# A change to a kernel

A Trainium2 kernel in raw Bass. Each change is traced through the code before it is run; then its result is given, and at the end why.

## The inputs

From the reference program:

~~~python
D_MODEL = 1024
BATCH = 1
SEQ = 256
DEPTH = 1
DEC_BATCH = 8
DEC_SEQ = 4
PAST_LEN = 2048
PAGE_SIZE = 128
HEAD_DIM = 64
NSA_HEADS = 8
NSA_KV_HEADS = 2
NSA_GROUP = NSA_HEADS // NSA_KV_HEADS
CMP_BLOCK = 32
CMP_STRIDE = 16
CMP_HIDDEN = 2 * HEAD_DIM
SEL_BLOCK = 64
N_SEL = 16
WINDOW = 512
FOX_HEADS = 8
D_FF = 3 * D_MODEL
CONV_W = 3
Q_BLOCK = 128
SEL_Q_BLOCK = 32
D_QA = NSA_HEADS * HEAD_DIM
D_KVA = NSA_KV_HEADS * HEAD_DIM
D_FOX = FOX_HEADS * HEAD_DIM
IN_SIZES = (D_QA, D_KVA, D_KVA, D_KVA, D_KVA, D_KVA, D_KVA, 3 * NSA_HEADS, D_FOX, D_FOX, D_FOX, FOX_HEADS, D_MODEL, D_MODEL)
D_IN = sum(IN_SIZES)
ATTN_SCALE = HEAD_DIM ** -0.5
FORGET_BIAS = 3.0
FORCED_SCORE = 1e6
NEG_INF = -1e30
TINY = 1e-30
EPS = 1e-6
kernel_name = 'nsa_fox_parallel_convffn_step'
~~~

The reference program's inputs, by name, type and shape:

~~~text
x_prompt: float32 [1, 256, 1024]
x_sample: float32 [8, 4, 1024]
cache_cmp_k: float32 [1, 160, 128, 2, 64]
cache_cmp_v: float32 [1, 160, 128, 2, 64]
cache_sel_k: float32 [1, 160, 128, 2, 64]
cache_sel_v: float32 [1, 160, 128, 2, 64]
cache_fox_k: float32 [1, 160, 128, 8, 64]
cache_fox_v: float32 [1, 160, 128, 8, 64]
cache_fox_logf: float32 [1, 160, 128, 8]
state_win_k: float32 [1, 8, 512, 2, 64]
state_win_v: float32 [1, 8, 512, 2, 64]
state_ffn_conv: float32 [1, 8, 2, 3072]
page_table: int32 [8, 16]
norm_attn_g: float32 [1, 1024]
w_in: float32 [1, 1024, 4896]
b_forget: float32 [1, 8]
q_norm_a_g: float32 [1, 64]
k_norm_cmp_g: float32 [1, 64]
k_norm_sel_g: float32 [1, 64]
k_norm_win_g: float32 [1, 64]
cmp_pe_k: float32 [1, 32, 64]
cmp_w1_k: float32 [1, 32, 64, 128]
cmp_b1_k: float32 [1, 128]
cmp_w2_k: float32 [1, 128, 64]
cmp_pe_v: float32 [1, 32, 64]
cmp_w1_v: float32 [1, 32, 64, 128]
cmp_b1_v: float32 [1, 128]
cmp_w2_v: float32 [1, 128, 64]
q_norm_b_g: float32 [1, 64]
k_norm_b_g: float32 [1, 64]
w_o_a: float32 [1, 512, 1024]
w_o_b: float32 [1, 512, 1024]
w_out: float32 [1, 1024, 1024]
norm_ffn_g: float32 [1, 1024]
w_up: float32 [1, 1024, 3072]
w_gate: float32 [1, 1024, 3072]
conv_w: float32 [1, 3, 3072]
conv_b: float32 [1, 3072]
w_down: float32 [1, 3072, 1024]
~~~

## The kernel

This version passes the check below. Parts that the changes do not touch are left out, as marked.

~~~python
from contextlib import ExitStack, contextmanager
import numpy as np
import concourse.bass as bass
from concourse import mybir
F32 = mybir.dt.float32
F32R = mybir.dt.float32r
I32 = mybir.dt.int32
U32 = mybir.dt.uint32
ALU = mybir.AluOpType
ACT = mybir.ActivationFunctionType
AX = mybir.AxisListType
P = 128
D = 1024
KD = D // P
SEQ = 256
QT = SEQ // P
DB, DS = 8, 4
NS = DB * DS
# ... lines 19 to 21 left out
HD = 64
NH = 8
NG = 2
NR = NH // NG
KVW = NG * HD
FW = NH * HD
CS = 16
NCH = PAST // CS
PCH = SEQ // CS
CH = 2 * HD
# ... lines 32 to 34 left out
FF = 3 * D
# ... lines 36 to 43 left out
(O_QA, O_CK, O_CV, O_SK, O_SV, O_WK, O_WV, O_NG, O_FQ, O_FK, O_FV, O_FF, O_GA, O_GB, D_IN) = np.cumsum(
    [0, FW, KVW, KVW, KVW, KVW, KVW, KVW, 3 * NH, FW, FW, FW, NH, D, D]).tolist()
ZW = O_GA
ZC = 356
# ... lines 48 to 56 left out
def shape_constants():
# ... lines 58 to 77 left out
    for half in range(2):
# ... lines 79 to 100 left out
    tok = np.zeros((P, 2, P), f)
    cum = np.zeros((P, 2, P), f)
    for half in range(2):
# ... lines 104 to 119 left out
        self.eng, self.state, self.sem = eng, state, sem
# ... lines 121 to 138 left out
class Core:
    def __init__(self, nc, ctx, dram):
        self.nc, self.ctx, self.d = nc, ctx, dram
# ... lines 142 to 144 left out
    def sem(self, name):
        if self.own is None:
            return self.ctx.enter_context(self.nc.semaphore(name))
        self.own.append(self.nc.alloc_semaphore(name=name))
        return self.own[-1]
    @contextmanager
    def stage(self):
# ... lines 152 to 155 left out
        self.nc.all_engine_barrier()
# ... lines 157 to 162 stand in the diff
        at = 0
        for name in CONST_GROUPS[group]:
            self.views[name] = t[:, at:at + self.widths[name]]
            at += self.widths[name]
        return lambda e: e.dma_start(t[:, :], src).then_inc(loaded, 16)
    def k(self, name):
        return self.views[name]
    def chain(self, eng, name):
        return Chain(eng, self.link_state[name], self.link_sem[name])
def split_high(nc, high, x):
    return nc.scalar.activation(high, x, ACT.Copy)
def split_low(nc, low, x, high):
    return nc.vector.tensor_tensor(low, x, high.bitcast(F32), ALU.subtract)
def product(nc, out, lhs, rhs, start, stop, **kw):
    (lh, ll), (rh, rl) = lhs, rhs
    nc.tensor.matmul(out, lh, rh, start=start, stop=False, **kw)
    nc.tensor.matmul(out, lh, rl, start=False, stop=False, **kw)
    return nc.tensor.matmul(out, ll, rh, start=False, stop=stop, **kw)
def bcast(ap, axis, n):
    a = ap.unsqueeze(axis)
    shape = list(a.shape)
    shape[axis] = n
# ... lines 185 to 187 left out
def stage_tokens(c, w, w_loaded):
    nc, d = c.nc, c.d
    with c.stage() as ctx:
        x = c.sb("x_rows", [P, 3, D], ctx=ctx)
        xn = c.sb("xn_rows", [P, 3, D], ctx=ctx)
        gain = c.sb("attn_gain", [P, D], ctx=ctx)
        ss = c.sb("x_sumsq", [P, 3], ctx=ctx)
# ... lines 195 to 198 left out
        rows = [P, P, NS]
# ... lines 200 to 259 left out
def stage_project(c, z, w, w_loaded):
    nc, d = c.nc, c.d
    with c.stage() as ctx:
# ... lines 263 to 265 left out
        high, low = c.sem("w_in_high_ready"), c.sem("w_in_low_ready")
# ... lines 267 to 269 left out
        first = lambda i: isinstance(i, int)
# ... lines 271 to 310 left out
                nc.tensor.matmul(c.ps[6 + n % 2][0:NS, 0:ZC], c.k("fold"), part[:, n * ZC:(n + 1) * ZC], start=True, stop=True).then_inc(folded, 1)
# ... lines 312 to 344 left out
def stage_heads(c, z, chunks):
    nc, d = c.nc, c.d
    normed_groups = [(O_QA, NH), (O_FQ, NH), (O_SK, NG), (O_WK, NG), (O_FK, NH)]
    NHD = sum(n for _, n in normed_groups)
    at = np.cumsum([0] + [n for _, n in normed_groups]).tolist()
    with c.stage() as ctx:
        sq = c.sb("head_squares", [P, 3, NHD, HD], ctx=ctx)
# ... lines 352 to 362 left out
        cols = lambda t, src, n: [src[:, t, r * P:(r + 1) * P] for r in range(n)]
# ... lines 364 to 386 left out
                        ins = nc.tensor.transpose(bank(t)[:, r * P:(r + 1) * P], src, c.k("ident"))
# ... lines 388 to 391 left out
                    ins = nc.tensor.transpose(c.ps[3][:, (n * QT + t) * P:(n * QT + t + 1) * P], z[:, t, off:off + KVW], c.k("ident"))
# ... lines 393 to 395 left out
                ins = nc.tensor.transpose(c.ps[4][0:HD, n * 2 * CS:(n + 1) * 2 * CS], chunks.pe_rows[:, n, :], c.k("ident")[0:2 * CS, 0:2 * CS])
# ... lines 397 to 491 left out
def stage_prompt(c, z):
# ... lines 493 to 495 left out
    with c.stage() as ctx:
# ... lines 497 to 502 left out
        qk, neg, probs = c.sem("p_logits_ready"), c.sem("p_max_ready"), c.sem("p_probs_ready")
# ... lines 504 to 533 left out
        def _(pe):
# ... lines 535 to 540 left out
            for n in range(U + 2):
# ... lines 542 to 570 left out
                if n >= 2:
# ... lines 572 to 576 left out
                    off = {"sel": O_SV, "win": O_WV, "fox": O_FV + pair * P}[br]
# ... lines 578 to 653 left out
def gather_sel_keys(c, half, b):
    table = c.d["cache_sel_k"][0].rearrange("n (e s) g h -> (n e) (s g h)", s=SLOTS)
    c.nc.gpsimd.indirect_dma_start(c.stream[b][:, :], None, table,
                                   bass.IndirectOffsetOnAxis(ap=c.eighth_row[:, half * 4 + b:half * 4 + b + 1], axis=0)).then_inc(c.sel_k_in[b], 16)
class ChunkInputs:
# ... lines 659 to 665 stand in the diff
        self.pe_in = c.sem("cmp_pe_rows_in")
        self.kgain = c.sb("cmp_k_gain", [P, 1], ctx=ctx)
        self.tails = c.sb("prompt_chunks_turned", [P, 2, CS, 2 + PCH], ctx=ctx)
        self.raw_in = [c.sem(f"chunk_rows_in{u}") for u in range(NB)]
        self.load = [c.sem(f"cmp_weights_in_{x}") for x in "kv"]
# ... lines 671 to 677 left out
    def load_w1(self, sp, n):
        for g in range(NG):
            for half in range(2):
                rows = slice(half * CS, (half + 1) * CS)
# ... lines 682 to 697 left out
NGR = 4
NSTEP = 2 * NGR * 4
GC = 2 * NCH
PEC, PRC = GC, GC + 2
CW = PRC + PCH + 2
def stage_compress(c, chunks, z_at):
# ... lines 704 to 706 left out
    cols = lambda G: PRC + PCH if G % NGR == 0 else GC
    with c.stage() as ctx:
        raw, w1, w2, b1, kgain, tails = chunks.raw, chunks.w1, chunks.w2, chunks.b1, chunks.kgain, chunks.tails
        raw_in, load, w2_in = chunks.raw_in, chunks.load, chunks.w2_in
        at = [z_at]
# ... lines 712 to 731 left out
        w_high, w_low = c.sem("cmp_w1_high_ready"), c.sem("cmp_w1_low_ready")
        turned, high, low, used = c.sem("chunks_turned"), c.sem("chunks_high_ready"), c.sem("chunks_low_ready"), c.sem("chunks_used")
# ... lines 734 to 867 left out
                        ins = nc.tensor.transpose(c.ps[7][:, t * P:(t + 1) * P], bc[:, t * NH:(t + 1) * NH, :].rearrange("p h c -> p (h c)"), c.k("ident"))
# ... lines 869 to 1008 left out
    half, v, k = fox_order()[n // 4]
# ... lines 1010 to 1014 left out
def stage_nsa_decode(c):
    nc, d = c.nc, c.d
    B4 = 4
# ... lines 1018 to 1021 left out
# ... lines 1022 to 1030 stand in the diff
        den = c.sb("nsa_sums", [P, 3], ctx=ctx)
# ... lines 1032 to 1047 left out
        qk, lcopy = c.sem("nsa_logits_ready"), c.sem("nsa_logits_copied")
# ... lines 1049 to 1104 left out
                    ins = nc.tensor.transpose(c.ps[b][:, s * P:(s + 1) * P], src, c.k("ident"))
                ins.then_inc(kturn, 1)
        @block.tensor
        def _(pe):
            for half in range(2):
                if half:
                    pe.wait_ge(lcopy, U + 1)
                for b in range(B4):
                    q = c.qb[:, half * 4 + b, :]
                    rows = slice(32 * b, 32 * b + 32)
# ... lines 1115 to 1156 left out
                        ins = nc.tensor.transpose(c.ps[bank][:, s * P:(s + 1) * P], L[br][:, (t0 + s) * P:(t0 + s + 1) * P], c.k("ident"))
# ... lines 1158 to 1173 left out
                nc.tensor.transpose(c.ps[6][:, P:2 * P], o[:, :], c.k("ident")).then_inc(out_turn, 1)
# ... lines 1175 to 1256 left out
                        link(nc.vector.tensor_tensor(eq[:, :, :].rearrange("p i j -> p (i j)"), eq[:, :, :].rearrange("p i j -> p (i j)"), c.k("before"), ALU.mult))
# ... lines 1258 to 1289 left out
def stage_fox_decode(c):
    nc, d = c.nc, c.d
# ... lines 1292 to 1298 stand in the diff
        after = c.sb("logf_after_slot", [P, SLOTS, DB, NH], ctx=ctx)
        total = c.sb("logf_of_partition", [P, DB, NH], ctx=ctx)
# ... lines 1301 to 1314 left out
        new_qk, qk, lcopy = c.sem("fox_new_logits"), c.sem("fox_logits_ready"), c.sem("fox_logits_copied")
# ... lines 1316 to 1320 left out
        def slot(half, v, k, b):
            n = order.index((half, v, k)) * B4 + b
            return n % R, 16 * (n // R + 1)
# ... lines 1324 to 1329 stand in the diff
            for n in range(B4, len(tiles)):
                if n >= R:
                    oh, ov, ok, ob = tiles[n - R]
# ... lines 1333 to 1346 left out
                    ins = nc.tensor.transpose(c.ps[j][:, s * P:(s + 1) * P], ring[r][:, s, j * P:(j + 1) * P], c.k("ident"))
# ... lines 1348 to 1363 left out
                        ins = nc.tensor.transpose(c.ps[f % 4][:, (s % 4) * P:(s % 4 + 1) * P], L[half][:, s * P:(s + 1) * P], c.k("ident"))
# ... lines 1365 to 1385 left out
                    ins = nc.tensor.transpose(c.ps[7][:, j * P:(j + 1) * P], o[:, j * P:(j + 1) * P], c.k("ident"))
# ... lines 1387 to 1448 left out
        def _(act):
            copy = lambda a, b: nc.scalar.activation(a, b, ACT.Copy)
            for n in range(2 * K4):
# ... lines 1452 to 1454 left out
                if n in (K4, 2 * K4 - 1):
                    half = n // (2 * K4 - 1)
                    act.wait_ge(shift, half + 1)
# ... lines 1458 to 1463 stand in the diff
            nc.vector.tensor_copy(nlx[:, :, :], bcast(c.neglf[:, 2, :], 2, DS)).then_inc(nlx_ready, 1)
            copy_keys(dve, 0, 0, 0, nc.vector.tensor_copy)
            dve.wait_ge(c.past_logf_in, 16 * DB)
# ... lines 1467 to 1496 left out
            for half in range(2):
                if half:
                    copy_probs(dve, 1, 0, nc.vector.tensor_copy)
                dve.wait_ge(exped, half + 1)
# ... lines 1501 to 1506 stand in the diff
                nc.vector.scalar_tensor_tensor(out=o[:, :], in0=c.ps[6 - half][:, :], scalar=dn, in1=c.k("foxhead"), op0=ALU.mult, op1=ALU.mult).then_inc(o_ready, 1)
                dve.wait_ge(o_turn, half + 1)
                for j in range(4):
# ... lines 1510 to 1530 stand in the diff
        m = [c.sb(f"merged{u}", [P, NTOK], ctx=ctx) for u in range(2)]
# ... lines 1532 to 1554 stand in the diff
        first = lambda i: isinstance(i, int)
# ... lines 1556 to 1562 left out
        def _(sp):
            def body(i):
# ... lines 1565 to 1580 stand in the diff
        def _(pool):
            pool.dma_start(gain[:, :], d["norm_ffn_g"].to_broadcast([P, D])).then_inc(gain_in, 16)
            pool.wait_ge(turned, 4)
            pool.dma_start(h[:, 0:2, :], d["x_prompt"].rearrange("b (t p) d -> p (b t) d", p=P)).then_inc(x_in, 16)
            pool.dma_start(h[0:NS, 2, :], d["x_sample"].rearrange("b s d -> (b s) d")).then_inc(x_in, 16)
        @block.tensor
        def _(pe):
            for i, src in enumerate((c.oa, c.oa, c.ob, c.ob)):
                for j in range(4):
                    ins = nc.tensor.transpose(c.ps[i][:, j * P:(j + 1) * P], src[:, i % 2, j * P:(j + 1) * P], c.k("ident"))
                ins.then_inc(turned, 1)
            pe.wait_ge(o_low, 4)
            def body(i):
                for u in range(2):
# ... lines 1595 to 1606 left out
                    for x in range(2):
                        for j in range(4):
                            ins = product(nc, c.ps[4 * u + 2 + x][:, 0:NTOK], (woh[u][:, x, j, :], wol[u][:, x, j, :]), (oh[:, x, j, :], ol[:, x, j, :]),
                                          start=(j == 0), stop=(j == 3))
# ... lines 1611 to 1628 stand in the diff
                    for q in range(4):
                        kk, n = k - 1 + q // 2, q % 2
# ... lines 1631 to 1649 stand in the diff
                act.wait_ge(turned, i + 1)
                split_high(nc, o_cols(oh, i), o_bank(i)).then_inc(o_high, 1)
# ... lines 1652 to 1662 stand in the diff
                    act.wait_ge(gated, 2 * f - 2)
                for x in range(2):
                    act.wait_ge(sums, 4 * f + x + 1)
                    nc.scalar.activation(sg[u][:, x, :], c.ps[4 * u + x][:, 0:NTOK], ACT.Sigmoid).then_inc(sig, 1)
                act.wait_ge(merged, f + 1)
                split_high(nc, mh[:, bass.ds(f, 1), :], m[u][:, 0:SEQ].unsqueeze(1)).then_inc(m_high, 1)
# ... lines 1669 to 1687 stand in the diff
            for i in range(4):
                dve.wait_ge(o_high, i + 1)
                split_low(nc, o_cols(ol, i), o_bank(i), o_cols(oh, i)).then_inc(o_low, 1)
            for x, src in enumerate((c.oaT, c.obT)):
# ... lines 1692 to 1701 stand in the diff
                for x in range(2):
                    dve.wait_ge(sig, 2 * f + x + 1)
                    dve.wait_ge(sums, 4 * f + 3 + x)
# ... lines 1705 to 1709 left out
                nc.vector.tensor_tensor(m[u][:, 0:SEQ], sg[u][:, 0, 0:SEQ], sg[u][:, 1, 0:SEQ], ALU.add).then_inc(merged, 1)
                dve.wait_ge(m_high, f + 1)
                split_low(nc, ml[:, bass.ds(f, 1), :], m[u][:, 0:SEQ].unsqueeze(1), mh[:, bass.ds(f, 1), :]).then_inc(m_low, 1)
# ... lines 1713 to 1752 stand in the diff
            ws.append(w)
    def load_up_gate(self, sp, i, u):
        for n, w in enumerate(("w_up", "w_gate")):
            sp.dma_start(self.w_ug[u][:, n, :, :],
                         self.c.d[w].rearrange("l (k p) f -> p (l k) f", p=P)[:, :, bass.ds(i * 4 * P + 2 * u * P, 2 * P)]).then_inc(self.ug_in[u], 16)
    def load_down(self, sp, i, u):
        sp.dma_start(self.w_dn[u][:, :, :], self.c.d["w_down"].rearrange("l (f p) e -> p (l f) e", p=P)[:, bass.ds(i * 4 + 2 * u, 2), :]).then_inc(self.dn_in[u], 16)
def stage_ffn(c, h, hTh, hTl, ffn):
    nc, d = c.nc, c.d
    rows = [P, P, NS]
    FT = FF // P
# ... lines 1764 to 1766 left out
    NL = 2 + 2 * DB
# ... lines 1768 to 1775 stand in the diff
        hidl = [c.sb(f"hidden_low{u}", [P, SEQ], F32R, ctx=ctx) for u in range(2)]
        ys = c.sb("y_sample_parts", [P, 512], ctx=ctx)
        ue = [c.sb(f"up_turned{u}", [P, UE], ctx=ctx) for u in range(2)]
# ... lines 1779 to 1797 stand in the diff
        def steps(i, split, take):
            for u in range(2):
                for f in range(2):
                    n = 4 * i + (2 * u + f)
                    split(n, u, f, not first(i) or n >= 2)
                    if not first(i) or n >= 1:
# ... lines 1804 to 1812 stand in the diff
                        sp.wait_ge(ug_low, 4 * i + 2 * u - 2)
                    if not first(i) or u:
# ... lines 1815 to 1822 left out
            sp.dma_start(d["y_sample"].rearrange("b s d -> (b s) d"), h[0:NS, 2, :]).then_inc(c.stored, 16)
            sp.wait_ge(lcopy, FT // 4)
            sp.dma_start(d["p_conv"].rearrange("l b w f -> (l b w) f"), last_rows[0:2, :]).then_inc(c.stored, 16)
            sp.dma_start(d["s_conv"].rearrange("l b w f -> (l b w) f"), last_rows[2:NL, :]).then_inc(c.stored, 16)
# ... lines 1827 to 1838 stand in the diff
                        cols = slice(n * 512, (n + 1) * 512)
                        tok = slice(t * P, (t + 1) * P)
# ... lines 1841 to 1875 left out
                ins = nc.tensor.matmul(c.ps[6 + n][0:NS, :], c.k("foldhalf")[:, n * NS:(n + 1) * NS], ys[:, :], start=True, stop=True)
            ins.then_inc(ys_folded, 1)
            for g in range(FT // 4):
                pe.wait_ge(kept, FT)
                if g >= 2:
                    pe.wait_ge(lcopy, g - 1)
                for k in range(4):
                    ins = nc.tensor.transpose(c.ps[g % 2][0:NL, k * P:(k + 1) * P], last[:, 4 * g + k, :], c.k("ident"))
                ins.then_inc(lturn, 1)
# ... lines 1885 to 1890 stand in the diff
                    act.wait_ge(g_sum, n - 1)
                split_high(nc, ugh[f][:, :, :, :], w_ug[u][:, :, :, f * P:(f + 1) * P]).then_inc(ug_high, 1)
            def take(m, u, f, used, pairs):
# ... lines 1894 to 1909 left out
                split_high(nc, hidh[f][:, :], hid[f][:, 0:SEQ]).then_inc(hid_high, 1)
# ... lines 1911 to 1913 left out
        def _(pool):
# ... lines 1915 to 1921 stand in the diff
                        n = 4 * i + 2 * u + f
                        if not first(i) or n >= 2:
                            pool.wait_ge(conv, n - 1)
                        seqs = ue[f][:, 2 + SEQ:].rearrange("p (b w) -> p b w", w=SW)
                        nc.gpsimd.tensor_copy(seqs[:, :, 0:2], st[:, bass.ds(i * 4 + 2 * u + f, 1), :].rearrange("p o (b w) -> p (o b) w", w=2)).then_inc(prefix, 1)
# ... lines 1927 to 1930 left out
            loop(pool, FT // 4, body)
        @block.vector
# ... lines 1933 to 1943 stand in the diff
                split_low(nc, ugl[f][:, :, :, :], w_ug[u][:, :, :, f * P:(f + 1) * P], ugh[f][:, :, :, :]).then_inc(ug_low, 1)
            def take(m, u, f, used, pairs):
# ... lines 1946 to 1980 left out
def build(nc, dram, widths):
    with ExitStack() as ctx:
# ... lines 1983 to 1987 left out
        c.ps = [banks[:, i * 512:(i + 1) * 512] for i in range(8)]
        c.pairs = [banks[:, i * 1024:(i + 1) * 1024] for i in range(4)]
# ... lines 1990 to 1992 left out
        c.fTh = c.sb("tokens_turned_high", [P, KD, NTOK], F32R)
        c.fTl = c.sb("tokens_turned_low", [P, KD, NTOK], F32R)
# ... lines 1995 to 2000 stand in the diff
        with ExitStack() as mid:
            c.pages = c.sb("pages", [P, DB], I32, ctx=mid)
# ... lines 2003 to 2016 left out
            with ExitStack() as prompt:
                z_at = -(-nc.sbuf_base // 32) * 32
# ... lines 2019 to 2030 stand in the diff
                stage_compress(c, chunks, z_at)
            c.stream += [c.sb(f"stream_rows{n}", [P, CS * KVW], ctx=mid) for n in range(4, 8)]
            c.past_logf, c.past_logf_in = c.sb("past_logf", [P, DB, SLOTS, NH], ctx=mid), c.sem("past_logf_in")
            stage_nsa_decode(c)
            stage_fox_decode(c)
        ffn = FfnWeights(c, ctx)
# ... lines 2037 to 2061 left out
    for n, shape in _OUT.items():
# ... lines 2063 to 2066 left out
~~~

## The check

Each version is built for the chip and then run in the instruction-level simulator with its race detector on. The run must end, and the outputs must be finite and agree with the reference within bounds. A version can fail by a data race, a semaphore race, a deadlock, NaN or inf, wrong values, a read of memory that it has not written, or a refusal by the build. The simulator fills memory that was never written with NaN and refuses most reads of bytes that still belong to an earlier tile. The race detector takes semaphore waits and drains, with what follows from them, as order. Queue order serves between TensorE's matmuls and transposes, except in the row-tile case below; on another engine it does not order a compute instruction's write after an earlier compute instruction's read, whatever the distance. It also counts as data races, when nothing orders them, two engines on one PSUM bank and 32-partition quadrant, reads included; two matmuls from different row tiles of one tiling mode into one bank and quadrant; and two Pool instructions in which different Q7 cores both read or both write the same 16 partitions, the cores being counted from each operand's start partition. A wait on an engine's compute instruction covers its earlier compute instructions. Most reads of SBUF or PSUM bytes last written under another tensor's name are refused, padding included.

## Change 1, to the kernel above

~~~diff
--- before.py
+++ after.py
@@ -157,6 +157,8 @@
         self.own = None
     def sb(self, name, shape, dt=F32, ctx=None):
         return (ctx or self.ctx).enter_context(self.nc.sbuf_tensor(name, shape, dt))
+    def at(self, name, shape, dt, offset):
+        return self.nc.alloc_sbuf_tensor_at(name, shape, dt, offset=self.bridge_at + offset)
     def constants(self, group, ctx, loaded):
         src = self.d[f"consts_{group}"]
         t = self.sb(f"consts_{group}", [P, src.shape[1]], ctx=ctx)
@@ -659,7 +661,7 @@
     def __init__(self, c, ctx):
         self.c = c
         self.raw = c.stream[0:NB]
-        self.w1 = c.sb("cmp_w1", [P, 2 * CS, CH], ctx=ctx)
+        self.w1 = c.at("cmp_w1", [P, 2 * CS, CH], F32, 8 * NH * SEQ)
         self.w2 = [c.sb(f"cmp_w2_{x}", [P, NG, KVW], ctx=ctx) for x in "kv"]
         self.b1 = c.sb("cmp_b1", [P, 2], ctx=ctx)
         self.pe_rows = c.sb("cmp_pe_rows", [2 * CS, 2, HD], ctx=ctx)
@@ -1022,9 +1024,8 @@
     W = {"sel": (SLOTS + 1) * P, "win": 5 * P, "cmp": P}
     with c.stage() as ctx:
         kraw, vraw = ([x[:, :].rearrange("p (s e) -> p s e", s=SLOTS) for x in c.stream[i:i + B4]] for i in (0, B4))
-        wk = c.sb("win_k_rows", [P, B4, 4, KVW], ctx=ctx)
-        wv = c.sb("win_v_rows", [P, B4, 4, KVW], ctx=ctx)
-        kT = [c.sb(f"keys_turned{u}", [P, B4, 4 * P], ctx=ctx) for u in range(2)]
+        wk, wv = (c.at(f"win_{x}_rows", [P, B4, 4, KVW], F32, (n + 2) * 4 * B4 * 4 * KVW) for n, x in enumerate("kv"))
+        kT = [c.at(f"keys_turned{u}", [P, B4, 4 * P], F32, u * 4 * B4 * 4 * P) for u in range(2)]
         L = {br: c.sb(f"{br}_logits", [P, W[br]], ctx=ctx) for br in W}
         pT = {br: c.sb(f"{br}_probs_turned", [P, W[br]], ctx=ctx) for br in W}
         mx = c.sb("nsa_negmax", [P, 3], ctx=ctx)
@@ -1292,7 +1293,7 @@
     B4, K4, R = 4, FOX_K4, len(c.stream)
     with c.stage() as ctx:
         ring = [x[:, :].rearrange("p (s e) -> p s e", s=4) for x in c.stream]
-        kT = [c.sb(f"fox_keys_turned{b}", [P, 4, 4 * P], ctx=ctx) for b in range(B4)]
+        kT = [c.at(f"fox_keys_turned{b}", [P, 4, 4 * P], F32, b * 4 * 4 * 4 * P) for b in range(B4)]
         L = [c.sb(f"fox_logits{half}", [P, (SLOTS + 1) * P], ctx=ctx) for half in range(2)]
         pT = c.sb("fox_probs_turned", [P, (SLOTS + 1) * P], ctx=ctx)
         lf = c.past_logf
@@ -1324,6 +1325,9 @@
         @block.sync
         def _(sp):
             load_consts(sp)
+            sp.wait_ge(qk, 2 * K4)
+            load_gates(c, sp, c.gates, c.gates_in, 0)
+            load_wo(c, sp, c.wo, c.wo_in, 0)
         @block.gpsimd
         def _(pool):
             tiles = [(*group, b) for group in order for b in range(B4)]
@@ -1458,6 +1462,8 @@
                     nc.scalar.activation(L[half][:, :], L[half][:, :], ACT.Exp, bias=nm[:, half:half + 1],
                                          accum_out=den[:, half:half + 1]).then_inc(exped, 1)
             copy_probs(act, 1, 1, copy)
+            act.wait_ge(c.gates_in, 32)
+            split_high(nc, c.gates_high[:, :, :, :], c.gates[:, :, :, :]).then_inc(c.merge_high, 1)
         @block.vector
         def _(dve):
             link = c.chain(dve, "vector")
@@ -1501,6 +1507,9 @@
                 dn = den[:, half:half + 1]
                 link(nc.vector.tensor_scalar(dn, dn, TINY, None, ALU.max))
                 link(nc.vector.reciprocal(dn, dn))
+                if half:
+                    dve.wait_ge(c.merge_high, 1)
+                    split_low(nc, c.gates_low[:, :, :, :], c.gates[:, :, :, :], c.gates_high[:, :, :, :]).then_inc(c.merge_low, 1)
                 dve.wait_ge(vused, (half + 1) * K4 * B4)
                 if half:
                     dve.wait_ge(o_turn, 1)
@@ -1510,21 +1519,26 @@
                     src = c.ps[7][:, j * P:(j + 1) * P].rearrange("p (b h t) -> p b t h", b=B4, t=DS)
                     ins = nc.vector.tensor_reduce(c.obT[:, j, half * 16:half * 16 + 16].rearrange("p (b t) -> p b t", t=DS), src, AX.X, ALU.add)
                 ins.then_inc(o_done, 1)
+def load_gates(c, sp, wg, loaded, at):
+    for x, off in enumerate((O_GA, O_GB)):
+        sp.dma_start(wg[:, x, :, :], c.d["w_in"].rearrange("l (k p) e -> p (l k) e", p=P)[:, :, bass.ds(at + off, P)]).then_inc(loaded, 16)
+def load_wo(c, sp, wo, loaded, at):
+    for x, name in enumerate(("w_o_a", "w_o_b")):
+        sp.dma_start(wo[:, x, :, :], c.d[name].rearrange("l (j p) e -> p (l j) e", p=P)[:, :, bass.ds(at, P)]).then_inc(loaded, 16)
 def stage_merge(c, h, hTh, hTl, ffn):
     nc, d = c.nc, c.d
     rows = [P, P, NS]
     R = 4
-    w_in = d["w_in"].rearrange("l (k p) e -> p (l k) e", p=P)
+    FT = FF // P
     with c.stage() as ctx:
-        wg = [c.sb(f"w_gates{u}", [P, 2, KD, P], ctx=ctx) for u in range(2)]
-        wgh = [c.sb(f"w_gates_high{u}", [P, 2, KD, P], F32R, ctx=ctx) for u in range(2)]
-        wgl = [c.sb(f"w_gates_low{u}", [P, 2, KD, P], F32R, ctx=ctx) for u in range(2)]
-        wo = [c.sb(f"w_o{u}", [P, 2, 4, P], ctx=ctx) for u in range(2)]
-        woh = [c.sb(f"w_o_high{u}", [P, 2, 4, P], F32R, ctx=ctx) for u in range(2)]
+        wg1_at = -(-nc.sbuf_base // 32) * 32
+        wg = [c.gates, c.sb("w_gates1", [P, 2, KD, P], ctx=ctx)]
+        wgh = [c.gates_high, c.sb("w_gates_high1", [P, 2, KD, P], F32R, ctx=ctx)]
+        wgl = [c.gates_low, c.sb("w_gates_low1", [P, 2, KD, P], F32R, ctx=ctx)]
+        wo = [c.wo, c.sb("w_o1", [P, 2, 4, P], ctx=ctx)]
+        woh = [c.wo_high, c.sb("w_o_high1", [P, 2, 4, P], F32R, ctx=ctx)]
         wol = [c.sb(f"w_o_low{u}", [P, 2, 4, P], F32R, ctx=ctx) for u in range(2)]
         wt = [c.sb(f"w_out_rows{r}", [P, D], ctx=ctx) for r in range(R)]
-        wth = [wgh[u][:, 0, :, :].rearrange("p k e -> p (k e)") for u in range(2)]
-        wtl = [wgl[u][:, 0, :, :].rearrange("p k e -> p (k e)") for u in range(2)]
         oh = c.sb("branch_out_high", [P, 2, 4, NTOK], F32R, ctx=ctx)
         ol = c.sb("branch_out_low", [P, 2, 4, NTOK], F32R, ctx=ctx)
         sg = [c.sb(f"merge_gates{u}", [P, 2, NTOK], ctx=ctx) for u in range(2)]
@@ -1532,23 +1546,34 @@
         mh = c.sb("merged_high", [P, KD, SEQ], F32R, ctx=ctx)
         ml = c.sb("merged_low", [P, KD, SEQ], F32R, ctx=ctx)
         ms = c.sb("merged_sample", [P, KD, NS], ctx=ctx)
-        hs = c.sb("h_sample_parts", [P, 512], ctx=ctx)
+        hs = c.wo[:, :, :, :].rearrange("p a j e -> p (a j e)")[:, 0:512]
+        taps_rows = hs[0:4 * FT, 0:P]
         hn = c.sb("h_normed", [P, 3, D], ctx=ctx)
+        st_rows = hn[0:2 * DB, :, :].rearrange("p t e -> p (t e)")
         gain = c.sb("ffn_gain", [P, D], ctx=ctx)
-        ss = c.sb("h_sumsq", [P, 3], ctx=ctx)
-        wg_in, wo_in = ([c.sem(f"{x}_in{u}") for u in range(2)] for x in ("w_gates", "w_o"))
-        tile_done = c.sem("h_tile0_done")
+        ss = c.sb("h_sumsq", [P, 4], ctx=ctx)
+        two = lambda x, i: x[:, i, :, :].rearrange("p k e -> p (k e)")
+        one = lambda x: x[:, :, :, :].rearrange("p a j e -> p (a j e)")
+        early = [[nc.alloc_sbuf_tensor_at(f"w_out_{x}{k}", [P, D], F32R, offset=(c.bridge_at, wg1_at)[k] + n * 4 * D)[:, :]
+                  for n, x in enumerate(("high", "low"))] for k in range(2)]
+        late = [x[:, :, :, :].rearrange("p a j n -> p (a j n)") for x in (oh, ol)]
+        wth, wtl = ([early[0][n], early[1][n], one(o[0]), two(x[1], 0), two(x[1], 1), one(o[1]), late[n][:, 0:D], late[n][:, D:2 * D]]
+                    for n, (x, o) in enumerate(((wgh, woh), (wgl, wol))))
+        wt_free = [4 * KD - 4, 4 * KD - 4, 4 * KD - 4, 4 * KD - 2, 4 * KD - 2, 4 * KD, 4 * KD, 4 * KD]
+        wg_in, wo_in = [c.gates_in, c.sem("w_gates_in1")], [c.wo_in, c.sem("w_o_in1")]
+        tile_done = c.sem("h_tiles_done")
+        conv_in, conv_turned = c.sem("conv_rows_in"), c.sem("conv_rows_turned")
         wt_in, x_in, gain_in = [c.sem(f"w_out_in{r}") for r in range(R)], c.sem("x_again_in"), c.sem("ffn_gain_in")
         turned, o_high, o_low = c.sem("prompt_out_turned"), c.sem("branch_out_high_ready"), c.sem("branch_out_low_ready")
-        w_high, w_low, sums = c.sem("merge_weights_high"), c.sem("merge_weights_low"), c.sem("merge_sums")
+        w_high, w_low, sums = c.merge_high, c.merge_low, c.sem("merge_sums")
         sig, gated, merged, m_high, m_low = c.sem("merge_gates_ready"), c.sem("branches_gated"), c.sem("merged_ready"), c.sem("merged_high_ready"), c.sem("merged_low_ready")
-        wt_high, wt_low, wt_split_done, wt_done = (c.sem(x) for x in (
-            "w_out_high_ready", "w_out_low_ready", "w_out_split_products_done", "w_out_rows_done"))
+        wt_high, wt_low, wt_done = (c.sem(x) for x in ("w_out_high_ready", "w_out_low_ready", "w_out_rows_done"))
         hs_ready, hs_folded = c.sem("h_sample_copied"), c.sem("h_sample_folded")
         h_ready, sq, root, hn_ready = c.sem("h_ready"), c.sem("h_squared"), c.sem("h_root"), c.sem("h_normed_ready")
         hturn, hhigh, hcopy = c.sem("h_turned"), c.sem("h_turned_high"), c.sem("h_turned_copied")
         turned_h = lambda x, g: x[:, 4 * (g % 2):4 * (g % 2) + 4, g // 2 * P:g // 2 * P + rows[g // 2]]
-        h_bank = lambda g: c.ps[4 + g % 2][:, :].rearrange("p (k n) -> p k n", k=4)[:, :, 0:rows[g // 2]]
+        h_bank = lambda g: c.ps[(4, 5, 4, 5, 6, 7)[g]][:, :].rearrange("p (k n) -> p k n", k=4)[:, :, 0:rows[g // 2]]
+        turn_order = (0, 1, 4, 5, 2, 3)
         o_bank = lambda i: c.ps[i][:, :].rearrange("p (j n) -> p j n", j=4)
         o_cols = lambda x, i: x[:, i // 2, :, (i % 2) * P:(i % 2 + 1) * P]
         block = ctx.enter_context(nc.Block())
@@ -1565,16 +1590,19 @@
                 for u in range(2):
                     if not first(i):
                         sp.wait_ge(w_low, 4 * i + 2 * u - 2)
-                    for x, off in enumerate((O_GA, O_GB)):
-                        sp.dma_start(wg[u][:, x, :, :], w_in[:, :, bass.ds(i * 2 * P + (off + u * P), P)]).then_inc(wg_in[u], 16)
-                    for x, name in enumerate(("w_o_a", "w_o_b")):
-                        sp.dma_start(wo[u][:, x, :, :], d[name].rearrange("l (j p) e -> p (l j) e", p=P)[:, :, bass.ds(i * 2 * P + u * P, P)]).then_inc(wo_in[u], 16)
+                    if not first(i) or u:
+                        load_gates(c, sp, wg[u], wg_in[u], i * 2 * P + u * P)
+                        load_wo(c, sp, wo[u], wo_in[u], i * 2 * P + u * P)
             loop(sp, KD // 2, body)
             for k in range(KD):
                 if k >= R:
                     sp.wait_ge(wt_done, (k - R) // 2 + 1)
                 sp.dma_start(wt[k % R][:, :], d["w_out"][0, k * P:(k + 1) * P, :]).then_inc(wt_in[k % R], 16)
                 if k == R - 1:
+                    sp.wait_ge(w_low, 2 * KD - 2)
+                    sp.dma_start(taps_rows[0:3 * FT, :], d["conv_w"][0].rearrange("w (f p) -> (w f) p", p=P)).then_inc(conv_in, 16)
+                    sp.dma_start(taps_rows[3 * FT:4 * FT, :], d["conv_b"][0].rearrange("(f p) -> f p", p=P)).then_inc(conv_in, 16)
+                    sp.dma_start(st_rows, d["state_ffn_conv"][0].rearrange("b w f -> (b w) f")).then_inc(conv_in, 16)
                     ffn.load_up_gate(sp, 0, 0)
                     ffn.load_down(sp, 0, 0)
         @block.gpsimd
@@ -1611,18 +1639,23 @@
                         ins.then_inc(sums, 1)
             loop(pe, KD // 2, body)
             pe.wait_ge(gated, 2 * KD - 2)
+            def out_products(t, n, k):
+                tok, cols = slice(t * P, (t + 1) * P), slice(n * 512, (n + 1) * 512)
+                return product(nc, c.ps[2 * t + n][:, :], (mh[:, k, tok], ml[:, k, tok]), (wth[k][:, cols], wtl[k][:, cols]),
+                               start=(k == 0), stop=(k == KD - 1))
+            def turn_h(g):
+                t, half = g // 2, g % 2
+                for k in range(4):
+                    ins = nc.tensor.transpose(h_bank(g)[:, k, :], hn[0:rows[t], t, (4 * half + k) * P:(4 * half + k + 1) * P],
+                                              c.k("ident")[0:rows[t], 0:rows[t]])
+                ins.then_inc(hturn, 1)
             for k in range(KD):
                 pe.wait_ge(m_low, k + 1)
                 pe.wait_ge(wt_low, k + 1)
-                for t in range(QT):
-                    tok = slice(t * P, (t + 1) * P)
-                    if k == KD - 1 and t:
-                        ins.then_inc(tile_done, 1)
-                    for n in range(2):
-                        cols = slice(n * 512, (n + 1) * 512)
-                        ins = product(nc, c.ps[2 * t + n][:, :], (mh[:, k, tok], ml[:, k, tok]), (wth[k % 2][:, cols], wtl[k % 2][:, cols]),
-                                      start=(k == 0), stop=(k == KD - 1))
-                ins.then_inc(wt_split_done, 1)
+                for n in range(2):
+                    ins = out_products(0, n, k)
+                if k == KD - 1:
+                    ins.then_inc(tile_done, 1)
                 if k == 1:
                     pe.wait_ge(gated, 2 * KD)
                 if k % 2:
@@ -1631,19 +1664,34 @@
                         ins = nc.tensor.matmul(c.ps[4][NS * q:NS * q + NS, :], ms[:, kk, :], wt[kk % R][:, n * 512:(n + 1) * 512],
                                                start=(k == 1), stop=(k == KD - 1))
                     ins.then_inc(wt_done, 1)
-            pe.wait_ge(hs_ready, 1)
+                if k == 5:
+                    pe.wait_ge(conv_in, 48)
+                    nc.tensor.transpose(c.ps[5][:, 0:4 * FT], taps_rows, c.k("ident")[0:4 * FT, 0:4 * FT])
+                    for f in range(FT):
+                        ins = nc.tensor.transpose(c.ps[6][:, f * 2 * DB:(f + 1) * 2 * DB], st_rows[:, f * P:(f + 1) * P], c.k("ident")[0:2 * DB, 0:2 * DB])
+                    ins.then_inc(conv_turned, 1)
             for n in range(2):
-                ins = nc.tensor.matmul(c.ps[6 + n][0:NS, :], c.k("foldhalf")[:, n * NS:(n + 1) * NS], hs[:, :], start=True, stop=True)
-            ins.then_inc(hs_folded, 1)
-            for g in range(6):
-                t, half = g // 2, g % 2
-                pe.wait_ge(hn_ready, t + 1)
-                if g >= 2:
-                    pe.wait_ge(hcopy, g - 1)
-                for k in range(4):
-                    ins = nc.tensor.transpose(c.ps[4 + g % 2][:, k * P:k * P + rows[t]], hn[0:rows[t], t, (4 * half + k) * P:(4 * half + k + 1) * P],
-                                              c.k("ident")[0:rows[t], 0:rows[t]])
-                ins.then_inc(hturn, 1)
+                for k in range(KD):
+                    ins = out_products(1, n, k)
+                    if (n, k) == (0, 3):
+                        pe.wait_ge(hs_ready, 1)
+                        pe.wait_ge(ffn.taps_ready, 2)
+                        for x in range(2):
+                            fold = nc.tensor.matmul(c.ps[6 + x][0:NS, :], c.k("foldhalf")[:, x * NS:(x + 1) * NS], hs[:, :], start=True, stop=True)
+                        fold.then_inc(hs_folded, 1)
+                    if (n, k) == (1, 3):
+                        pe.wait_ge(hn_ready, 1)
+                        for g in range(2):
+                            turn_h(g)
+                    if (n, k) == (1, 6):
+                        pe.wait_ge(hn_ready, 2)
+                        for g in range(4, 6):
+                            turn_h(g)
+                ins.then_inc(tile_done, 1)
+            for g in range(2, 4):
+                pe.wait_ge(hn_ready, g + 1)
+                pe.wait_ge(hcopy, g - 1)
+                turn_h(g)
         @block.scalar
         def _(act):
             for i in range(4):
@@ -1652,11 +1700,14 @@
             for x, src in enumerate((c.oaT, c.obT)):
                 split_high(nc, oh[:, x, :, SEQ:NTOK], src[:, :, :]).then_inc(o_high, 1)
             def split(n, u, used):
-                act.wait_ge(wg_in[u], (n - u) * 16 + 32)
+                if not first(n) or n:
+                    act.wait_ge(wg_in[u], (n - u) * 16 + 32)
+                    if used:
+                        act.wait_ge(sums, 4 * n - 4)
+                    split_high(nc, wgh[u][:, :, :, :], wg[u][:, :, :, :]).then_inc(w_high, 1)
+                act.wait_ge(wo_in[u], (n - u) * 16 + 32)
                 if used:
                     act.wait_ge(sums, 4 * n - 4)
-                split_high(nc, wgh[u][:, :, :, :], wg[u][:, :, :, :]).then_inc(w_high, 1)
-                act.wait_ge(wo_in[u], (n - u) * 16 + 32)
                 split_high(nc, woh[u][:, :, :, :], wo[u][:, :, :, :]).then_inc(w_high, 1)
             def take(f, u, used):
                 if used:
@@ -1669,19 +1720,19 @@
             loop(act, KD // 2, lambda i: steps(i, split, take))
             for k in range(KD):
                 act.wait_ge(wt_in[k % R], 16 * (k // R + 1))
-                if k < 2:
-                    act.wait_ge(sums, 4 * (KD - 1 + k))
-                else:
-                    act.wait_ge(wt_split_done, k - 1)
-                split_high(nc, wth[k % 2], wt[k % R][:, :]).then_inc(wt_high, 1)
-                if k == 0:
+                act.wait_ge(w_low, 2 * KD)
+                act.wait_ge(sums, wt_free[k])
+                split_high(nc, wth[k], wt[k % R][:, :]).then_inc(wt_high, 1)
+                if k == R - 1:
                     take(KD - 1, 1, True)
-            for t in range(3):
-                act.wait_ge(sq, t + 1)
+            act.wait_ge(ffn.ug_in[0], 32)
+            split_high(nc, ffn.ugh[0][:, :, :, :], ffn.w_ug[0][:, :, :, 0:P]).then_inc(ffn.ug_high, 1)
+            for i, t in enumerate((0, 2, 1)):
+                act.wait_ge(sq, i + 1)
                 nc.scalar.activation(ss[0:rows[t], t:t + 1], ss[0:rows[t], t:t + 1], ACT.Sqrt, bias=c.eps[0:rows[t], :]).then_inc(root, 1)
-            for g in range(6):
-                act.wait_ge(hturn, g + 1)
-                split_high(nc, turned_h(hTh, g), h_bank(g)).then_inc(hhigh, 1)
+                for g in range(2 * t, 2 * t + 2):
+                    act.wait_ge(hturn, turn_order.index(g) + 1)
+                    split_high(nc, turned_h(hTh, g), h_bank(g)).then_inc(hhigh, 1)
         @block.vector
         def _(dve):
             link = c.chain(dve, "vector")
@@ -1692,10 +1743,9 @@
                 dve.wait_ge(o_high, 5 + x)
                 split_low(nc, ol[:, x, :, SEQ:NTOK], src[:, :, :], oh[:, x, :, SEQ:NTOK]).then_inc(o_low, 1)
             def split(n, u, used):
-                dve.wait_ge(w_high, 2 * n + 1)
-                if used:
-                    dve.wait_ge(sums, 4 * n - 4)
-                split_low(nc, wgl[u][:, :, :, :], wg[u][:, :, :, :], wgh[u][:, :, :, :]).then_inc(w_low, 1)
+                if not first(n) or n:
+                    dve.wait_ge(w_high, 2 * n + 1)
+                    split_low(nc, wgl[u][:, :, :, :], wg[u][:, :, :, :], wgh[u][:, :, :, :]).then_inc(w_low, 1)
                 dve.wait_ge(w_high, 2 * n + 2)
                 split_low(nc, wol[u][:, :, :, :], wo[u][:, :, :, :], woh[u][:, :, :, :]).then_inc(w_low, 1)
             def take(f, u, used):
@@ -1713,40 +1763,62 @@
             loop(dve, KD // 2, lambda i: steps(i, split, take))
             for k in range(KD):
                 dve.wait_ge(wt_high, k + 1)
-                if k >= 2:
-                    dve.wait_ge(wt_split_done, k - 1)
-                split_low(nc, wtl[k % 2], wt[k % R][:, :], wth[k % 2]).then_inc(wt_low, 1)
-                if k == 0:
+                split_low(nc, wtl[k], wt[k % R][:, :], wth[k]).then_inc(wt_low, 1)
+                if k == R - 1:
                     take(KD - 1, 1, True)
+            dve.wait_ge(conv_turned, 1)
+            nc.vector.tensor_copy(ffn.taps[:, :], c.ps[5][:, 0:4 * FT]).then_inc(ffn.taps_ready, 1)
+            nc.vector.tensor_copy(ffn.st[:, :, :], c.ps[6][:, 0:2 * DB * FT].rearrange("p (f s) -> p f s", f=FT)).then_inc(ffn.taps_ready, 1)
+            dve.wait_ge(ffn.ug_high, 1)
+            split_low(nc, ffn.ugl[0][:, :, :, :], ffn.w_ug[0][:, :, :, 0:P], ffn.ugh[0][:, :, :, :]).then_inc(ffn.ug_low, 1)
             dve.wait_ge(x_in, 32)
             dve.wait_ge(gain_in, 16)
-            for t in range(3):
+            def add(t, cols, into):
                 r = rows[t]
-                if t == 0:
-                    dve.wait_ge(tile_done, 1)
-                if t == 1:
-                    dve.wait_ge(wt_done, KD // 2)
-                    nc.vector.tensor_copy(hs[:, :], c.ps[4][:, :]).then_inc(hs_ready, 1)
-                if t == 2:
-                    dve.wait_ge(hs_folded, 1)
-                sums_h = c.pairs[t if t < 2 else 3][0:r, :]
-                nc.vector.tensor_tensor(h[0:r, t, :], sums_h, h[0:r, t, :], ALU.add).then_inc(h_ready, 1)
-                dve.wait_ge(h_ready, t + 1)
-                nc.vector.tensor_tensor_reduce(hn[0:r, t, :], h[0:r, t, :], h[0:r, t, :], 1.0 / D, 0.0, ALU.mult, ALU.add, ss[0:r, t:t + 1]).then_inc(sq, 1)
-            for t in range(3):
+                sums_h = c.pairs[t if t < 2 else 3][0:r, cols]
+                link(nc.vector.tensor_tensor(h[0:r, t, cols], sums_h, h[0:r, t, cols], ALU.add))
+                return nc.vector.tensor_tensor_reduce(hn[0:r, t, cols], h[0:r, t, cols], h[0:r, t, cols], 1.0 / D, 0.0, ALU.mult, ALU.add,
+                                                      ss[0:r, into:into + 1])
+            def norm(t, cols):
                 r = rows[t]
-                dve.wait_ge(root, t + 1)
-                link(nc.vector.reciprocal(ss[0:r, t:t + 1], ss[0:r, t:t + 1]))
-                nc.vector.scalar_tensor_tensor(out=hn[0:r, t, :], in0=h[0:r, t, :], scalar=ss[0:r, t:t + 1], in1=gain[0:r, :],
+                nc.vector.scalar_tensor_tensor(out=hn[0:r, t, cols], in0=h[0:r, t, cols], scalar=ss[0:r, t:t + 1], in1=gain[0:r, cols],
                                                op0=ALU.mult, op1=ALU.mult).then_inc(hn_ready, 1)
-            for g in range(6):
-                dve.wait_ge(hhigh, g + 1)
+            def low(g, i):
+                dve.wait_ge(hhigh, i + 1)
                 split_low(nc, turned_h(hTl, g), h_bank(g), turned_h(hTh, g)).then_inc(hcopy, 1)
+            whole, halves = slice(0, D), (slice(0, 512), slice(512, D))
+            dve.wait_ge(wt_done, KD // 2)
+            nc.vector.tensor_copy(hs[:, :], c.ps[4][:, :]).then_inc(hs_ready, 1)
+            dve.wait_ge(tile_done, 1)
+            add(0, whole, 0).then_inc(sq, 1)
+            dve.wait_ge(hs_folded, 1)
+            add(2, whole, 2).then_inc(sq, 1)
+            for i, t in enumerate((0, 2)):
+                dve.wait_ge(root, i + 1)
+                link(nc.vector.reciprocal(ss[0:rows[t], t:t + 1], ss[0:rows[t], t:t + 1]))
+                norm(t, whole)
+            dve.wait_ge(tile_done, 2)
+            link(add(1, halves[0], 1))
+            for i, g in enumerate((0, 1, 4, 5)):
+                low(g, i)
+            dve.wait_ge(tile_done, 3)
+            link(add(1, halves[1], 3))
+            nc.vector.tensor_tensor(ss[:, 1:2], ss[:, 1:2], ss[:, 3:4], ALU.add).then_inc(sq, 1)
+            dve.wait_ge(root, 3)
+            link(nc.vector.reciprocal(ss[:, 1:2], ss[:, 1:2]))
+            for half in halves:
+                norm(1, half)
+            for i, g in enumerate((2, 3)):
+                low(g, 4 + i)
 class FfnWeights:
     def __init__(self, c, ctx):
         self.c = c
         self.slot = lambda u, ctx: (c.sb(f"w_up_gate{u}", [P, 2, KD, 2 * P], ctx=ctx), c.sb(f"w_down{u}", [P, 2, D], ctx=ctx))
         self.w_ug, self.w_dn = [[x] for x in self.slot(0, ctx)]
+        self.ugh, self.ugl = [c.gates_high], [c.gates_low]
+        self.ug_high, self.ug_low = c.sem("w_up_gate_high_ready"), c.sem("w_up_gate_low_ready")
+        self.taps, self.st = c.sb("conv_taps", [P, 4 * (FF // P)], ctx=ctx), c.sb("conv_state_turned", [P, FF // P, 2 * DB], ctx=ctx)
+        self.taps_ready = c.sem("conv_taps_ready")
         self.ug_in, self.dn_in = [c.sem(f"w_up_gate_in{u}") for u in range(2)], [c.sem(f"w_down_in{u}") for u in range(2)]
     def second_slot(self, ctx):
         for ws, w in zip((self.w_ug, self.w_dn), self.slot(1, ctx)):
@@ -1768,8 +1840,8 @@
     with c.stage() as ctx:
         ffn.second_slot(ctx)
         w_ug, w_dn, ug_in, dn_in = ffn.w_ug, ffn.w_dn, ffn.ug_in, ffn.dn_in
-        ugh = [c.sb(f"w_up_gate_high{u}", [P, 2, KD, P], F32R, ctx=ctx) for u in range(2)]
-        ugl = [c.sb(f"w_up_gate_low{u}", [P, 2, KD, P], F32R, ctx=ctx) for u in range(2)]
+        ugh = [ffn.ugh[0], c.sb("w_up_gate_high1", [P, 2, KD, P], F32R, ctx=ctx)]
+        ugl = [ffn.ugl[0], c.sb("w_up_gate_low1", [P, 2, KD, P], F32R, ctx=ctx)]
         dnh = [c.sb(f"w_down_high{u}", [P, D], F32R, ctx=ctx) for u in range(2)]
         dnl = [c.sb(f"w_down_low{u}", [P, D], F32R, ctx=ctx) for u in range(2)]
         hidh = [c.sb(f"hidden_high{u}", [P, SEQ], F32R, ctx=ctx) for u in range(2)]
@@ -1779,19 +1851,16 @@
         uc = [c.sb(f"conv{u}", [P, UC], ctx=ctx) for u in range(2)]
         gl = [c.sb(f"gelu{u}", [P, UE], ctx=ctx) for u in range(2)]
         hid = [c.sb(f"hidden{u}", [P, NTOK], ctx=ctx) for u in range(2)]
-        taps_rows = c.sb("conv_rows", [4 * FT, P], ctx=ctx)
-        taps = c.sb("conv_taps", [P, 4 * FT], ctx=ctx)
-        st = c.sb("conv_state_turned", [P, FT, 2 * DB], ctx=ctx)
+        taps, st = ffn.taps, ffn.st
         last = c.sb("conv_new_state", [P, FT, NL], ctx=ctx)
         last_rows = c.sb("conv_state_and_new_rows", [NL, FF], ctx=ctx)
-        st_rows = last_rows[0:2 * DB, :]
-        taps_in, taps_turn, taps_ready = c.sem("conv_rows_in"), c.sem("conv_rows_turned"), c.sem("conv_taps_ready")
         u_sum, g_sum, down_done = c.sem("up_sums"), c.sem("gate_sums_ffn"), c.sem("down_products_done")
         ue_out, prefix, kept, conv, gelu, hid_ready = (c.sem(x) for x in (
             "up_copied", "conv_prefix_ready", "conv_state_kept", "conv_ready", "gelu_ready", "hidden_ready"))
         zeroed, lturn, lcopy, y_ready = c.sem("prompt_prefix_zeroed"), c.sem("new_state_turned"), c.sem("new_state_copied"), c.sem("y_ready")
-        ug_high, ug_low, dn_high, dn_low, hid_high, hid_low = (c.sem(x) for x in (
-            "w_up_gate_high_ready", "w_up_gate_low_ready", "w_down_high_ready", "w_down_low_ready", "hidden_high_ready", "hidden_low_ready"))
+        ug_high, ug_low = ffn.ug_high, ffn.ug_low
+        dn_high, dn_low, hid_high, hid_low = (c.sem(x) for x in (
+            "w_down_high_ready", "w_down_low_ready", "hidden_high_ready", "hidden_low_ready"))
         ys_ready, ys_folded, pair_done = c.sem("y_sample_copied"), c.sem("y_sample_folded"), c.sem("sample_products_done")
         block = ctx.enter_context(nc.Block())
         first = lambda i: isinstance(i, int)
@@ -1804,9 +1873,6 @@
                         take(n - 1, u if f else 1 - u, 1 - f, not first(i) or n >= 3, 2 * i + (u if f else u - 1))
         @block.sync
         def _(sp):
-            sp.dma_start(taps_rows[0:3 * FT, :], d["conv_w"][0].rearrange("w (f p) -> (w f) p", p=P)).then_inc(taps_in, 16)
-            sp.dma_start(taps_rows[3 * FT:4 * FT, :], d["conv_b"][0].rearrange("(f p) -> f p", p=P)).then_inc(taps_in, 16)
-            sp.dma_start(st_rows[:, :], d["state_ffn_conv"][0].rearrange("b w f -> (b w) f")).then_inc(taps_in, 16)
             def body(i):
                 for u in range(2):
                     if not first(i):
@@ -1827,12 +1893,6 @@
             sp.wait_ge(c.stored, 16 * (c.n_stored + 4))
         @block.tensor
         def _(pe):
-            pe.wait_ge(taps_in, 48)
-            nc.tensor.transpose(c.ps[0][:, 0:4 * FT], taps_rows[:, :], c.k("ident")[0:4 * FT, 0:4 * FT]).then_inc(taps_turn, 1)
-            for f in range(FT):
-                ins = nc.tensor.transpose(c.ps[1][:, f * 2 * DB:(f + 1) * 2 * DB], st_rows[:, f * P:(f + 1) * P], c.k("ident")[0:2 * DB, 0:2 * DB])
-            ins.then_inc(taps_turn, 1)
-            pe.wait_ge(taps_ready, 2)
             def down(f, start):
                 for t in range(QT):
                     for n in range(2):
@@ -1885,6 +1945,8 @@
         @block.scalar
         def _(act):
             def split(n, u, f, used):
+                if first(n) and n == 0:
+                    return
                 if f == 0:
                     act.wait_ge(ug_in[u], (n - 2 * u) * 8 + 32)
                 if used:
@@ -1915,7 +1977,6 @@
             for u in range(2):
                 ins = nc.gpsimd.memset(ue[u][:, 0:2], 0.0)
             ins.then_inc(zeroed, 1)
-            pool.wait_ge(taps_ready, 2)
             def body(i):
                 for u in range(2):
                     for f in range(2):
@@ -1933,11 +1994,9 @@
         def _(dve):
             link = c.chain(dve, "vector")
             dve.wait_ge(zeroed, 1)
-            dve.wait_ge(taps_turn, 2)
-            nc.vector.tensor_copy(taps[:, :], c.ps[0][:, 0:4 * FT]).then_inc(taps_ready, 1)
-            nc.vector.tensor_copy(st[:, :, :], c.ps[1][:, 0:2 * DB * FT].rearrange("p (f s) -> p f s", f=FT)).then_inc(taps_ready, 1)
-            dve.wait_ge(taps_ready, 2)
             def split(n, u, f, used):
+                if first(n) and n == 0:
+                    return
                 dve.wait_ge(ug_high, n + 1)
                 if used:
                     dve.wait_ge(g_sum, n - 1)
@@ -1995,6 +2054,14 @@
         c.eps = c.sb("eps", [P, 1])
         c.oaT = c.sb("nsa_sample_out_turned", [P, 4, NS])
         c.obT = c.sb("fox_sample_out_turned", [P, 4, NS])
+        c.bridge_at = -(-nc.sbuf_base // 32) * 32
+        c.sb("bridge", [P, 4 * 2 * KD * P])
+        c.gates = c.at("w_gates0", [P, 2, KD, P], F32, 0)
+        c.gates_high, c.gates_low = (c.at(f"w_gates_{x}0", [P, 2, KD, P], F32R, 8 * KD * P * (n + 1)) for n, x in enumerate(("high", "low")))
+        c.wo = c.at("w_o0", [P, 2, 4, P], F32, 24 * KD * P)
+        c.wo_high = c.at("w_o_high0", [P, 2, 4, P], F32R, 28 * KD * P)
+        c.gates_in, c.wo_in = c.sem("w_gates_in0"), c.sem("w_o_in0")
+        c.merge_high, c.merge_low = c.sem("merge_weights_high"), c.sem("merge_weights_low")
         c.stored, c.cmp_rows_out = c.sem("results_stored"), c.sem("cmp_rows_stored")
         offs = np.cumsum([0] + [n for _, n in KEPT]).tolist()
         c.kept_at = {name: (offs[i], KEPT[i][1]) for i, name in enumerate(("sv", "wv", "ng", "fv", "ff"))}
@@ -2019,12 +2086,11 @@
                 z = c.sb("z", [P, 3, ZW], ctx=prompt)
                 with ExitStack() as early:
                     c.xsT = c.sb("sample_turned", [P, KD, NS], ctx=early)
-                    w = [c.sb(f"w_in_slot{u}", [P, KD, ZC], ctx=early) for u in range(2)]
+                    w = [c.at(f"w_in_slot{u}", [P, KD, ZC], F32, u * 4 * KD * ZC) for u in range(2)]
                     w_loaded = [c.sem(f"w_in_loaded{u}") for u in range(2)]
                     stage_tokens(c, w, w_loaded)
                     stage_project(c, z, w, w_loaded)
-                c.qp = c.sb("nsa_q_prompt", [P, NH, SEQ], ctx=prompt)
-                c.fqp = c.sb("fox_q_prompt", [P, NH, SEQ], ctx=prompt)
+                c.qp, c.fqp = (c.at(f"{x}_q_prompt", [P, NH, SEQ], F32, n * 4 * NH * SEQ) for n, x in enumerate(("nsa", "fox")))
                 chunks = ChunkInputs(c, prompt)
                 stage_heads(c, z, chunks)
                 stage_prompt(c, z)
~~~

### Trace

**Step 1. The hunks in order.**
- `Core.at`: allocates at `bridge_at + offset`.
- `ChunkInputs`: `cmp_w1` moves to offset 16384.
- NSA decode: `wk`, `wv`, `kT` move into the bridge.
- Fox decode: `kT[b]` moves to `b*8192`. SP prefetches gates and `w_o` after `qk`. Act and DVE split slot 0, using `merge_high` and `merge_low`.
- `stage_merge`: slot 0 comes from the bridge. `wth`/`wtl` become eight separate places. Conv rows load and turn here. Tile order, banks, `sq`, `root`, `hn_ready`, `hturn` and `hcopy` are reordered.
- `FfnWeights`/`stage_ffn`: first up/gate split, `taps` and `st` move into merge, and waits on `taps_turn`/`taps_ready` go.
- `build`: the bridge, its tensors, four semaphores, `w_in_slot{u}`, `qp`, `fqp`.

**Step 2. Does everything fit in the bridge?** The bridge is 4·2·8·128 floats, 32768 bytes per partition.
- `gates` 0–8192, high 8192–16384, low 16384–24576, `wo` 24576–28672, `wo_high` 28672–32768.
- `w_in_slot`: 8·356·4 = 11392 each, ending at 22784.
- `qp` 0–8192, `fqp` to 16384, `cmp_w1` 16384–32768.
- NSA `kT` 0–16384, `wk` 16384–24576, `wv` to 32768. Fox `kT` 4·8192.

All fit. NSA, fox and merge each lose 32768 bytes of their own, so those peaks do not grow. The early stage gains about 10 KB and FFN about 16 KB; the totals cannot be formed from the printed lines.

**Step 3. Lifetimes across stages.** `w_in_slot` ends with `stage_project`; `qp`, `fqp` and `w1` come later and are disjoint from each other. The later sets follow, with `self.nc.all_engine_barrier()` between stages. Each reader uses the name its own stage wrote. One place is open: `stage_compress` places tensors from `z_at`, and `qp`/`fqp` no longer follow `z`. Lines 712–731 are left out, so whether it went past `z` cannot be seen.

**Step 4. Fox prefetch: are all keys read before the gates land?** SP has `sp.wait_ge(qk, 2 * K4)`. Act's loop over `range(2 * K4)` fits that as the final count, though the increment line is left out. PE's completed `qk` covers its `kT` reads, and the act/DVE copies that fed them. Two DMAs raise `gates_in` to 32, and act waits for 32 before writing over `kT[1]`. DVE waits `merge_high` 1 before `kT[2]`. Could this deadlock? Act's wait follows its last `copy_probs`; DVE's follows its own `copy_probs(dve, 1, 0)`. Nothing printed in act's last copies needs the later DVE output, so there is no cycle. The `wo` DMA may cross the barrier; its consumer waits `wo_in` 32.

**Step 5. Merge loop counts.** Fox leaves `merge_high` = `merge_low` = 1. At n=0 the gate split is skipped and `wo` gives 2; DVE waits `2 * n + 2` = 2. At n=1 it waits 3 and 4; after n=7 both are 16. At n=2 act wants `wg_in[0]` at 64: 32 from fox plus 32 from i=1. SP's reload waits `w_low` 2, both splits. DVE lost its `sums` wait, but `w_high` 2n+1 is raised by an act instruction queued behind `act.wait_ge(sums, 4 * n - 4)`; the order is inherited.

**Step 6. The eight `w_out` places.** Act waits `w_low` 16 plus `wt_free` = 28, 28, 28, 30, 30, 32, 32, 32.
- k=0,1 lie over raw `wg[0]` and `wg[1]` (high 4096, low 4096). Only act and DVE read those, and `w_low` 16 ends that.
- k=2 is `woh[0]`/`wol[0]`, last read at f=6: 28 closes it.
- k=3,4 are halves of slot 1's gates: 30 is f=7's two gate sums, which act takes as `4 * f + x + 1`.
- k=5 and `oh`/`ol` need 32. The flattened 2304 holds 2048.

DVE's low writes follow `wt_high`, so they carry the same waits. The early tensors have their own names, and are written fully before reading.

**Step 7. Does moving `take(KD - 1)` to k=3 stall anything?** Act k=0..3 needs the first four loads, `w_low` 16 and `sums` 30, which PE gives from its loop. Then take 7 runs on both engines. PE at k=1 waits `gated` 16, which depends on nothing after k=0. Its `wt_done` 1 frees loads 4 and 5, and k=3 frees 6 and 7. No cycle.

**Step 8. Conv rows.** `taps_rows` is 96×128 of `c.wo`. SP waits `w_low` 14, so slot 0's last split (n=6) is over. Three DMAs reach 48, and PE waits 48 at k=5. Outputs are 96 columns in bank 5 and 24·16 = 384 in bank 6, both free after `gated` 16. DVE copies after `conv_turned`; PE folds into bank 6 after `taps_ready` 2. `hs` overwrites the rows only after `wt_done` 4, past the transposes on PE. `st_rows` in `hn` is likewise finished before `add(0)`. `ugh[0]` is `gates_high`, last read at f=6; act has passed `sums` 32 and `w_low` 16.

**Step 9. The tail, by hand.** PE marks `tile_done` 1 at k=7. At (0,3) it folds banks 6 and 7 after `hs_ready`. `tile_done` is 2 after n=0.
- DVE: `add(0)`, `hs_folded`, `add(2)`, giving `sq` 1, 2. Act gives `root` 1, then waits `hturn` 1, 2.
- DVE's `norm(0)` gives `hn_ready` 1, and PE at (1,3) turns g=0,1 into banks 4 and 5. Act moves on to `root` 2; `norm(2)`; PE at (1,6) turns 4,5 into banks 6 and 7, already read by `add(2)`.
- DVE adds half of tile 1 from bank 2 while PE writes bank 3: different banks. The Trainium skill's PSUM page puts a collision only within one bank and quadrant.
- Lows follow 0, 1, 4, 5. At `tile_done` 3 comes the second half, into column 3; the two sums are linked before the add. `sq` 3, `root` 3, `hn_ready` 3 and 4.
- PE g=2 wants `hn_ready` 3 and `hcopy` 1; g=3 wants 4 and 2. These free banks 4 and 5 in turn.

Interleaved groups hold bank 2 or 3 while transposes start in 4–7; the skill confines a first matmul's clearing to its own bank, so no partial sum is lost. Inner `ins` in `turn_h` is local, so `tile_done` stays on the product.

**Step 10. FFN.** `ug_high` and `ug_low` start at 1; n=0 returns, and n=1 waits 2. Its skipped `ug_in[0]` wait was already made by act in merge. The removed tap waits are covered by the stage barrier, and no printed reader of `taps_turn` remains. `FfnWeights` is built outside a stage, so its semaphores persist.

**Step 11. Weighing.** No printed line yields a fault. The riskiest access is the gates DMA over fox's live keys, closed by `sp.wait_ge(qk, 2 * K4)`. What remains is the unseen overlay from `z_at`, and the `qk` increment. A pass is the forecast.

Verdict before the run: it passes the check (chance of passing: 78 in 100).

### Result

The version passed the check. It also gave the right result on a Trainium2 chip.

## Why change 1 passed

A near version deadlocked:

~~~text
DeadlockException: Deadlock detected!
simulate(): machine quiescent with 22 timeline(s) still parked — deadlock:
  Core 0: PE waits for DVE, DVE waits for ACT, ACT waits for SP, SP waits for PE.
  The program has branches, so an instruction said to be still to come may never run.
  Core 0: PE is stuck at I-8062 (Matmult, kernel.py:1664): branches_gated (Sem159) is 14 and must be >= 16. DVE I-8546 (TensorTensor, kernel.py:1755) would add 1, but comes 2 instructions after I-8543, where DVE is stuck; 1 more instruction would add to it.
[cut]
~~~

From that version to this one:

~~~diff
--- before.py
+++ after.py
@@ -1724,5 +1724,5 @@
                 act.wait_ge(sums, wt_free[k])
                 split_high(nc, wth[k], wt[k % R][:, :]).then_inc(wt_high, 1)
-                if k == 4:
+                if k == R - 1:
                     take(KD - 1, 1, True)
             act.wait_ge(ffn.ug_in[0], 32)
@@ -1765,5 +1765,5 @@
                 dve.wait_ge(wt_high, k + 1)
                 split_low(nc, wtl[k], wt[k % R][:, :], wth[k]).then_inc(wt_low, 1)
-                if k == 4:
+                if k == R - 1:
                     take(KD - 1, 1, True)
             dve.wait_ge(conv_turned, 1)
~~~

The riskiest place is where `take(KD - 1, 1, True)` stands among the `w_out` splits. The four row buffers hold rows 0 to 3. SP may reload one only after `sp.wait_ge(wt_done, (k - R) // 2 + 1)`, which is 1 for row 4. PE raises `wt_done` first at k=1, behind `pe.wait_ge(gated, 2 * KD)`, that is 16. Seven takes give 14; the last two increments come from DVE's take 7, which also needs ACT's take 7. With `if k == R - 1:` both engines run it after row 3, using only rows loaded freely and `sums` up to 32 from PE's finished loop.

The near version had `if k == 4:`. ACT then needs row 4 (`wt_in[0]` at 32) before its take, and DVE needs `wt_high` 5. The message shows PE stuck with `branches_gated` at 14 of 16, and DVE's missing increment two instructions past where DVE is stuck. It names the cycle PE, DVE, ACT, SP. The exact ACT and SP waits are cut; in the printed `w_out` loops, ACT's only wait on SP at row 4 is `wt_in[0]`, and SP's only wait on PE is `wt_done`.

The deciding rule comes from the code: the last take must precede the first split whose row needs a reused buffer. The result was also right on the chip.

The trace in hindsight. Step 7 decided it: the first four loads suffice for take 7, and `wt_done` 1 frees rows 4 and 5. Its "depends on nothing after k=0" holds only for PE's rounds; on ACT and DVE, `gated` 16 follows splits k=0..3, and one round later would close the cycle.

Step 2 is false in "NSA, fox and merge each lose 32768 bytes": merge gives up five slot-0 tensors, 32768, and also `hs`, 2048, so 34816. Its conclusion stands.

Step 3 is false in "Each reader uses the name its own stage wrote": `c.wo`, `c.gates_high` and `c.gates_low` are filled in fox and read in merge, and `ugh[0]` and `ugl[0]` are filled in merge and used in FFN. What holds is that each reader uses the tensor name that last wrote the bytes. Step 3 left the `z_at` overlay open and step 4 rested on a left-out `qk` increment; the pass settles both for the checker, as does the space left unsummed in step 2.

To carry over. When work is moved later in a loop over a ring of R buffers, check that it does not land behind a load whose reuse wait depends, through other engines, on that same work.
